# A change to a kernel

A Trainium2 kernel in raw Bass. Each change is traced through the code before it is run; then its result is given, and at the end why.

## The inputs

From the reference program:

~~~python
D_MODEL = 1024
BATCH = 1
SEQ = 256
DEPTH = 1
CHUNK = 64
RWKV_HEAD_DIM = 64
RWKV_WIDTH = D_MODEL
RWKV_HEADS = RWKV_WIDTH // RWKV_HEAD_DIM
CONV_WIDTH = D_MODEL
CONV_KERNEL = 31
DECAY_LORA = D_MODEL // 16
A_LORA = D_MODEL // 16
V_LORA = D_MODEL // 32
G_LORA = D_MODEL // 8
D_FF = -(-8 * D_MODEL // (3 * 256)) * 256
N_IN_COLS = 3 * RWKV_WIDTH + 2 * CONV_WIDTH + 2 * D_MODEL
RMS_EPS = 1e-6
LN_EPS = 1e-5
GN_EPS = 64e-5
DEPTH_2 = 2
N_MIXERS = 2
N_SSD = (DEPTH_2 + 1) // 2
N_FOX = DEPTH_2 // 2
EPS = 1e-6
SSD_EXPAND = 2
SSD_D_INNER = SSD_EXPAND * D_MODEL
SSD_HEAD_DIM = 64
SSD_HEADS = SSD_D_INNER // SSD_HEAD_DIM
SSD_GROUPS = 4
SSD_HPG = SSD_HEADS // SSD_GROUPS
SSD_STATE = 128
SSD_CONV = 4
SSD_CHUNK = 128
SSD_CONV_DIM = SSD_D_INNER + 2 * SSD_GROUPS * SSD_STATE
SSD_IN_DIM = SSD_D_INNER + SSD_CONV_DIM + SSD_HEADS
FOX_HEAD_DIM = 64
FOX_HEADS = D_MODEL // FOX_HEAD_DIM
FOX_D = FOX_HEADS * FOX_HEAD_DIM
FOX_IN_DIM = 4 * FOX_D + FOX_HEADS
def setup_inputs(seed=0):
    out = dict(first_inputs(seed))
    for name, value in second_inputs(seed + 1).items():
        if name != "x":
            out[name + "_2"] = value
    return out
def setup_inputs(seed=0):
    import zlib
    import numpy as np
    out = dict(_drawn_inputs(seed))
    spreads = {}
    factors = {'decay_w1': 4.08,
     'decay_w2': 4.126,
     'k_k': 2.744,
     'gn_b': 8.0,
     'conv_b': 4.208,
     'conv_ln_b': 8.0,
     'mix_norm_g_2': 6.533,
     'ffn_norm_g_2': 8.0,
     'ssd_conv_b_2': 7.052,
     'ssd_d_2': 145.309,
     'ssd_norm_g_2': 8.0,
     'fox_b_f_2': 12.407,
     'fox_q_norm_g_2': 88.845,
     'fox_k_norm_g_2': 34.262,
     'ffn_conv_b_2': 8.0,
     'final_norm_g_2': 22.673}
    for name, (base, spread) in spreads.items():
        noise = np.random.default_rng([zlib.crc32(name.encode()), seed]).standard_normal(out[name].shape)
        drawn = base * np.exp(spread * noise) if base else spread * noise
        out[name] = __import__('jax').numpy.asarray(drawn.astype(out[name].dtype))
    for name, factor in factors.items():
        out[name] = (out[name] * factor).astype(out[name].dtype)
    return out
~~~

## The kernel

This version passes the check below. Parts that the changes do not touch are left out, as marked.

~~~python
from contextlib import ExitStack
import concourse.bass as bass
from concourse import mybir
F32 = mybir.dt.float32
F32R = mybir.dt.float32r
ALU = mybir.AluOpType
ACT = mybir.ActivationFunctionType
AX_X = mybir.AxisListType.X
P = 128
T = 256
D = 1024
KC = D // P
# ... lines 13 to 23 left out
SSD_INNER, SSD_HEADS, SSD_GROUPS, SSD_TAPS = 2048, 32, 4, 4
SSD_Z, SSD_XBC = SSD_INNER // P, (SSD_INNER + 2 * SSD_GROUPS * P) // P
FOX_HEADS = 16
GLU_TAPS = 3
MASKED = -1e30
class Layer:
# ... lines 30 to 33 left out
    def first_k(self, u):
        g = u % self.k_split
        return sum(self.nkc[:g])
# ... lines 37 to 48 left out
def build(nc, a, out, stop=99, dump=None):
    ctx = ExitStack()
    with ctx:
        sems = {}
        def sem(name):
            if name not in sems:
                sems[name] = ctx.enter_context(nc.semaphore(name))
            return sems[name]
# ... lines 57 to 61 left out
        x_res = sb("x_res", [P, KC, T])
        x_hi = sb("x_hi", [P, KC, T], F32R)
        x_lo = sb("x_lo", [P, KC, T], F32R)
# ... lines 65 to 82 left out
        heads_col = sb("heads_col", [SSD_HEADS, 4])
        fox_g = sb("fox_g", [P, 4])
        d_skip = sb("d_skip", [P, SSD_Z])
        par_rows = params_of(a)
        col, n_rows = {}, 0
        for name, n, _ in par_rows:
            col[name] = n_rows
            n_rows += n
        par_tiles = -(-n_rows // P)
        par = sb("par", [P, n_rows])
# ... lines 93 to 105 left out
        x_tok = pj[:, 40:48, :].rearrange("p a b -> p (a b)").rearrange("p (c d) -> p c d", c=2)
        par_tok = pj[:, 48:52, :].rearrange("p a b -> p (a b)")[:, 0:par_tiles * P].rearrange("p (t c) -> p t c", c=P)
# ... lines 108 to 146 left out
        yz_hi = nc.alloc_sbuf_tensor_at("yz_hi", [P, SSD_Z, T], F32R, offset=arena_base + 56 * T * 4)
        yz_lo = nc.alloc_sbuf_tensor_at("yz_lo", [P, SSD_Z, T], F32R, offset=arena_base + 16 * T * 4)
# ... lines 149 to 156 left out
        fox_stat = pj[:, 80, :].rearrange("p (s h) -> p s h", h=FOX_HEADS)
# ... lines 158 to 161 left out
        pb = [ctx.enter_context(nc.psum_tensor(f"pb{i}", [P, 512], F32)) for i in range(8)]
# ... lines 163 to 172 left out
        def k_split(ap, nkc, parts):
            v = ap.rearrange("(k p) n -> p k n", p=P)
            def source(u):
                k0 = sum(nkc[:u % parts])
# ... lines 177 to 182 left out
        L = {}
# ... lines 184 to 193 left out
        layer("rk", cols(w_in, 0), [KC] * 4)
# ... lines 195 to 211 left out
        layer("fox_f", narrow(a["fox_w_in_2"][0], 4 * D, FOX_HEADS), [KC], dmas=(1, 0))
# ... lines 213 to 239 left out
        def units(eng, ly, body, lead=0):
# ... lines 241 to 244 left out
            if pairs:
                with eng.Fori(lead // 2, lead // 2 + pairs) as i:
# ... lines 247 to 257 left out
        def pe_layer(pe, ly, hi, lo, in_ready, in_base, hook=None, after_first=None):
            def body(u, p, last):
                part = u % ly.k_split if isinstance(u, int) else 0
                k0, nk = (ly.first_k(u), ly.nkc[u]) if isinstance(u, int) else (0, KC)
                first, final = part == 0, part == ly.k_split - 1
                group = u // ly.k_split if isinstance(u, int) else u
                for m in range(M_PER_UNIT):
                    pe.wait_ge(sem("w_lo_ready"), ly.item0 + M_PER_UNIT * u + m + 1)
                    if first:
                        pe.wait_ge(sem("evac_done"), ly.evac0 + M_PER_UNIT * group + m + 1)
                    for k in range(nk):
                        if isinstance(u, int) and u < ly.k_split and m == 0:
                            pe.wait_ge(sem(in_ready), in_base + k0 + k + 1)
                        o = pb[m][:, 0:T]
                        pe.matmul(o, w_hi[m][:, k, :], hi[:, k0 + k, :], start=first and k == 0, stop=False)
                        pe.matmul(o, w_hi[m][:, k, :], lo[:, k0 + k, :], start=False, stop=False)
                        mm = pe.matmul(o, w_lo[m][:, k, :], hi[:, k0 + k, :], start=False, stop=final and k == nk - 1)
                    mm.then_inc(sem("block_done"), 1)
                    if after_first and isinstance(u, int) and u == 0 and m == 0:
                        after_first()
                    if hook:
                        hook(u, m)
            units(pe, ly, body, lead=2)
# ... lines 281 to 294 left out
        def ahead(split, eng, ly):
            for m in range(LOOKAHEAD):
                split(eng, ly, 0, 0, m)
        def split_next(split, eng, ly, nxt, u, p, m, last):
            if m + LOOKAHEAD < M_PER_UNIT:
                split(eng, ly, u, p, m + LOOKAHEAD)
            elif not last:
                split(eng, ly, u + 1, (p + 1) % 2, m + LOOKAHEAD - M_PER_UNIT)
            elif nxt:
                split(eng, nxt, 0, 0, m + LOOKAHEAD - M_PER_UNIT)
# ... lines 305 to 317 left out
                        dve.wait_ge(sem("block_done"), ly.item0 + M_PER_UNIT * u + m + 1 + BANKS)
                        out_block(u // ly.k_split if isinstance(u, int) else u, m)
                    if rest_last:
                        split_next(dve_rest, dve, ly, nxt, u, p, m, last)
                    if hook:
                        hook(u, m)
            units(dve, ly, body)
        def par_col(name, i):
            c = col[name]
            return par[:, c + i:c + i + 1] if isinstance(i, int) else par[:, bass.ds(c + i, 1)]
        def tile(base, i):
            return pj[:, base + i, :]
        class Chain:
            def __init__(self, eng, name):
                self.eng, self.sem, self.n = eng, sem(name), 0
            def go(self, ins):
                ins.then_inc(self.sem, 1)
                self.n += 1
            def sync(self):
                self.eng.wait_ge(self.sem, self.n)
            def link(self, ins):
                self.go(ins)
                self.sync()
        X_BASE = {0: 0, 1: 4 * KC, 2: 5 * KC, 3: 6 * KC, 4: 7 * KC, "fox": 8 * KC, 5: 9 * KC}
        RSTD_NORM, RSTD_BRANCH = (1, 3, 5, 6, 7, 8, 9), (2, 4)
        par_dmas = sum(1 + (col[n] + r - 1) // P - col[n] // P for n, r, _ in par_rows)
        NORMS = [("pre_mix_norm", 0), ("pre_ffn_norm", 0), ("mix_norm_g_2", 0), ("ffn_norm_g_2", 0),
                 ("mix_norm_g_2", KC), ("ffn_norm_g_2", KC)]
        block = ctx.enter_context(nc.Block())
        STAGE = {"rk": 1, "v": 2, "lora_in": 2, "lora_out": 2, "ug": 3, "z": 3, "conv_out": 6, "rwkv_out": 6, "w_out": 6,
                 "up0": 7, "down0": 7, "ssd_z": 8, "ssd_xbc": 8, "ssd_dt": 8, "ssd_out": 8, "up1": 9, "down1": 9,
                 "fox_qk": 10, "fox_f": 10, "fox_vg": 10, "fox_out": 10, "up2": 11, "down2": 11}
        @block.sync
        def _(sp):
            sp.dma_start(x_tok, a["x"][0].rearrange("(c p) d -> p c d", p=P)).then_inc(sem("x_loaded"), 16)
            for ly in order:
                if stop < STAGE[ly.name]:
                    break
                s0 = ly.u0 % 2
                if ly.name == "lora_out":
                    for half in range(2):
                        sp.wait_ge(sem(ly.free[half][0][0]), ly.free[half][0][1])
                    flat = raw[s0][:, :, :].rearrange("p k n -> p (k n)")
                    for i, (n, rows) in enumerate((("decay_w2", 64), ("a_2", 64), ("g_2", 128))):
                        sp.dma_start(flat[0:rows, D * i:D * i + D], a[n][0]).then_inc(sem(f"landed{s0}0"), 16)
                    continue
                def body(u, p, last):
                    s = (ly.u0 + p) % 2
                    nk = ly.nkc[u] if isinstance(u, int) else KC
                    for half in range(2):
                        parts = [x for x in ly.sources(u) if x[0].start // HALF == half]
                        if not parts:
                            continue
                        if not isinstance(u, int):
                            sp.wait_ge(sem("w_lo_ready"), ly.item0 + M_PER_UNIT * (u - 2) + M_PER_UNIT // 2 * (half + 1))
                        elif ly.free[half][u]:
                            sp.wait_ge(sem(ly.free[half][u][0]), ly.free[half][u][1])
                        for c, src in parts:
                            sp.dma_start(raw[s][:, 0:nk, c], src).then_inc(sem(f"landed{s}{half}"), 16)
                if ly is order[0]:
                    for u in range(len(ly)):
                        body(u, u % 2, False)
                elif ly.name == "z":
                    for u in range(len(ly)):
                        if u == 3:
                            sp.wait_ge(sem("dve_stages"), INVERSES_MADE)
                            sp.dma_start(sub_out, mt).then_inc(sem("inverse_dma"), 16)
                            sp.wait_ge(sem("inverse_dma"), 16)
                            sp.dma_start(lab_t, sub_out.rearrange("y j t -> j y t")).then_inc(sem("inverse_dma"), 16)
                        body(u, u % 2, False)
                else:
                    units(sp, ly, body)
            if stop < 12:
                sp.wait_ge(sem("small_loaded"), 16 * 9)
                sp.wait_ge(sem("dump_ready"), 1)
                sp.dma_start(dump[0], eval(dump[1], dict(x_res=x_res, pj=pj, sub=sub, slot=slot, lab_t=lab_t, rstd=rstd, mt=mt, bk=bk, R=R, K=K))).then_inc(sem("out_done"), 16)
                sp.wait_ge(sem("out_done"), 16)
                return
            for c in range(2):
                sp.wait_ge(sem("y_tok_ready"), 2 * (c + 1))
                sp.dma_start(out[0, c * P:(c + 1) * P, :], y_tok[:, c, :]).then_inc(sem("out_done"), 16)
            sp.wait_ge(sem("out_done"), 32)
        @block.gpsimd
        def _(pool):
            ch = Chain(pool, "pool_chain")
            go, sync, link = ch.go, ch.sync, ch.link
# ... lines 404 to 409 left out
            for i, e in enumerate((RMS_EPS, LN_EPS, GN_EPS)):
# ... lines 411 to 424 left out
            for b in range(4):
                rows = slice(32 * b, 32 * b + 32)
                link(pool.tensor_copy(g_mask[rows, 0:CHUNK], tri[rows, rows]))
                link(pool.tensor_tensor(g_mask[rows, CHUNK:2 * CHUNK], tri[rows, rows], ident[rows, rows], ALU.subtract))
# ... lines 429 to 432 left out
            def par_tiles_of(name, i):
                c = col[name] + KC * i
                return par[:, c:c + KC].unsqueeze(2).broadcast_to([P, KC, T])
# ... lines 436 to 440 left out
            pool.wait_ge(sem("x_ready"), KC)
            link(pool.tensor_tensor(h, x_res[:, :, :], par_tiles_of("pre_mix_norm", 0), ALU.mult))
            pool.wait_ge(sem("rstd_ready"), RSTD_NORM[0])
            link(pool.tensor_tensor(h, h, rstd[:, :].unsqueeze(1).broadcast_to([P, KC, T]), ALU.mult))
            shift_less(xx, h)
            for i, dst in enumerate((KK, A, G)):
# ... lines 447 to 486 left out
            def silu_tiles(ly, n):
                src = g_tile if n == 0 else c_tile
                def body(u, p, last):
                    for m in range(2):
                        pool.wait_ge(sem("glu_sig"), FC * n + 2 * u + m + 1)
                        pool.tensor_tensor(s_tile[m], s_tile[m], src[m], ALU.mult).then_inc(sem("silu_step"), 1)
# ... lines 493 to 506 left out
            def xbc_silu(u, p, last):
                for m in range(M_PER_UNIT):
                    j = 4 * u + m
                    t = xbc[:, j, :] if isinstance(u, int) else pj[:, bass.ds(SSD_Z + j, 1), :].rearrange("p a b -> p (a b)")
# ... lines 511 to 514 left out
            pool.tensor_tensor(xdt_end.rearrange("p (h d) -> p h d", d=HEAD),
                               xdt[:, 0, :].rearrange("p (h d) -> p h d", d=HEAD),
                               tok_heads[:, 4, :].unsqueeze(2).broadcast_to([P, SSD_HEADS, HEAD]), ALU.mult).then_inc(sem("xdt_end_ready"), 1)
            pool.wait_ge(sem("st_done"), SSD_GROUPS)
            for i in range(16):
                c, hq = divmod(i, 8)
                if i >= 2:
                    pool.wait_ge(sem("bc_done"), i - 1)
                pool.tensor_tensor(seg[i % 2].rearrange("p (h l) -> p h l", l=P), tri[:, :].unsqueeze(1).broadcast_to([P, 4, P]),
                                   tok_heads[:, c, 4 * hq:4 * hq + 4].unsqueeze(2).broadcast_to([P, 4, P]), ALU.mult).then_inc(sem("seg_ready"), 1)
            if stop <= 8:
                return
            silu_tiles(L["up1"], 1)
            if stop <= 9:
                return
            pool.wait_ge(sem("fox_arena_free"), 1)
            link(pool.memset(fox_mask, 0.0))
            link(pool.affine_select(out=fox_mask[:, P:T], in_=fox_mask[:, P:T], compare_op=ALU.is_ge, fill=MASKED,
                                    base=0, pattern=[[-1, P]], channel_multiplier=1))
            pool.nop().then_inc(sem("fox_mask_ready"), 1)
            if stop <= 10:
                return
            silu_tiles(L["up2"], 2)
        @block.scalar
        def _(act):
            ch = Chain(act, "act_chain")
            go, sync, link = ch.go, ch.sync, ch.link
            n = 0
            for name, rows, src in par_rows:
                c0, r0 = col[name], 0
                while r0 < rows:
                    t, p0 = divmod(c0 + r0, P)
                    m = min(rows - r0, P - p0)
                    act.dma_start(par_tok[p0:p0 + m, t, :], src[r0:r0 + m, :]).then_inc(sem("par_loaded"), 16)
                    n += 1
                    r0 += m
            assert n == par_dmas
            for i, name in enumerate(("ssd_dt_bias_2", "ssd_a_log_2")):
                act.dma_start(heads_col[:, i:i + 1], a[name][0].rearrange("(h a) -> h a", a=1)).then_inc(sem("small_loaded"), 16)
            act.dma_start(heads_col[0:FOX_HEADS, 2:3], a["fox_b_f_2"][0].rearrange("(h a) -> h a", a=1)).then_inc(sem("small_loaded"), 16)
            for h in range(2):
                for i, name in enumerate(("fox_q_norm_g_2", "fox_k_norm_g_2")):
                    act.dma_start(fox_g[64 * h:64 * h + 64, i:i + 1], a[name][0].rearrange("(d a) -> d a", a=1)).then_inc(sem("small_loaded"), 16)
                act.dma_start(d_skip[64 * h:64 * h + 64, :],
                              a["ssd_d_2"][0].rearrange("(m t a) -> t a m", t=2, a=1)[h].broadcast_to([64, SSD_Z]), allow_slow_non_contiguous=True).then_inc(sem("small_loaded"), 16)
            def norm_in(n, between=None):
                name, o = NORMS[n]
                for k in range(KC):
                    act.wait_ge(sem("x_ready"), KC * n + k + 1)
                    act.activation(x_hi[:, k, :], x_res[:, k, :], ACT.Copy, scale=par_col(name, o + k)).then_inc(sem("x_hi_ready"), 1)
                if between:
                    between()
                for k in range(KC):
                    act.activation(sub[:, k, :], x_res[:, k, :], ACT.Square).then_inc(sem("sq_ready"), 1)
            def inverse_root(bank):
                link(act.activation(rs[:, :], pb[bank][:, 0:T], ACT.Ln, bias=eps[:, 0:1], scale=1.0 / D))
                act.activation(rstd[:, :], rs[:, :], ACT.Exp, scale=-0.5).then_inc(sem("rstd_ready"), 1)
            def norm_root(n, bank=7):
                act.wait_ge(sem("ssq_done"), n + 1)
                inverse_root(bank)
            act.wait_ge(sem("const_ready"), 1)
            norm_in(0, lambda: ahead(act_head, act, L["rk"]))
            norm_root(0)
            act_layer(act, L["rk"])
            if stop <= 1:
                return
            act.wait_ge(sem("lora1_done"), 1)
            act.activation(lora_w, pb[4][0:64, 0:T], ACT.Tanh).then_inc(sem("lora_mid"), 1)
            act.wait_ge(sem("lora1_done"), 2)
            act.activation(lora_a, pb[5][0:64, 0:T], ACT.Copy).then_inc(sem("lora_mid"), 1)
            act.wait_ge(sem("lora1_done"), 3)
            act.activation(lora_g, pb[6][:, 0:T], ACT.Sigmoid).then_inc(sem("lora_mid"), 1)
            for f, (dst, bias) in enumerate(((W, "decay_w0"), (A, "a_0"), (G, None))):
# ... lines 588 to 693 left out
            for k in range(KC):
                act.wait_ge(sem("mix_in"), k + 1)
                act.activation(x_hi[:, k, :], slot(GATE)[:, k, :], ACT.Copy).then_inc(sem("x_hi_ready"), 1)
# ... lines 697 to 712 left out
            def mixed_head(j):
                act.wait_ge(sem("mix_in"), KC + 1 + j + 1)
                act.activation(x_hi[:, j, :], slot(ZC)[:, j, :], ACT.Copy).then_inc(sem("x_hi_ready"), 1)
# ... lines 716 to 720 left out
            def branch_squares(i, first, tiles):
                for k in tiles:
# ... lines 723 to 738 left out
            def ffn(n, up, down, nxt=None, down_hook=None):
                src = g_tile if n == 0 else c_tile
                def sig(u, m):
# ... lines 742 to 745 left out
                    act.activation(s_tile[m], src[m], ACT.Sigmoid).then_inc(sem("glu_sig"), 1)
# ... lines 747 to 781 left out
            def xbc_hook(u, m):
                def tile_of(j):
                    return xbc[:, j, :] if isinstance(j, int) else pj[:, bass.ds(SSD_Z + j, 1), :].rearrange("p a b -> p (a b)")
# ... lines 785 to 790 left out
            def xbc_sigmoids(u):
                for i in range(M_PER_UNIT):
# ... lines 793 to 795 left out
                    t = xbc[:, j, :] if isinstance(u, int) else pj[:, bass.ds(M_PER_UNIT * (u + SSD_Z // M_PER_UNIT) + i, 1), :].rearrange("p a b -> p (a b)")
# ... lines 797 to 801 left out
            act.wait_ge(sem("small_loaded"), 16 * 9)
            go(act.activation(heads_col[:, 3:4], heads_col[:, 1:2], ACT.Exp))
# ... lines 804 to 825 left out
            for i in range(16):
                c, hq = divmod(i, 8)
# ... lines 828 to 877 left out
            def k_norm(u, m):
                if (u, m) == (0, 0):
                    head_squares(1, k_t, L["fox_qk"].evac1)
                if (u, m) == (0, 2):
                    act.wait_ge(sem("abs_ready"), 2)
                    link(act.activation(dt_e[0:FOX_HEADS, :], dt_e[0:FOX_HEADS, :], ACT.Exp, scale=-1.0))
                    act.activation(dt_e[0:FOX_HEADS, :], dt_e[0:FOX_HEADS, :], ACT.Ln, bias=1.0).then_inc(sem("log_ready"), 1)
# ... lines 885 to 890 left out
            def o_head(k):
                act.wait_ge(sem("o_ready"), k + 1)
                act.activation(x_hi[:, k, :], o_fox[:, k, :], ACT.Copy).then_inc(sem("x_hi_ready"), 1)
            steps = 2 * FOX_HEADS
# ... lines 895 to 917 left out
            for k in range(KC):
                act.wait_ge(sem("x_ready"), KC * 6 + k + 1)
                act.activation(sub[:, k, :], x_res[:, k, :], ACT.Square).then_inc(sem("sq_ready"), 1)
            norm_root(6)
        @block.vector
        def _(dve):
            ch = Chain(dve, "dve_chain")
            go, sync, link = ch.go, ch.sync, ch.link
            stt, tt, ts = dve.scalar_tensor_tensor, dve.tensor_tensor, dve.tensor_scalar
            def halt():
                sync()
                dve.nop().then_inc(sem("dump_ready"), 1)
            def norm_rest(n):
                name, o = NORMS[n]
                for k in range(KC):
                    dve.wait_ge(sem("x_hi_ready"), X_BASE[n] + k + 1)
                    stt(x_lo[:, k, :], x_res[:, k, :], par_col(name, o + k), x_hi[:, k, :].bitcast(F32),
                        ALU.mult, ALU.subtract).then_inc(sem("x_lo_ready"), 1)
            def norm_scale(n):
                dve.wait_ge(sem("rstd_ready"), RSTD_NORM[n])
            def scaled(dst):
                def out_block(u, m):
                    j = M_PER_UNIT * u + m
                    o = dst(j) if isinstance(u, int) else pj[:, bass.ds(j + dst(None), 1), :].rearrange("p a b -> p (a b)")
                    tt(o, pb[m][:, 0:T], rstd[:, :], ALU.mult).then_inc(sem("evac_done"), 1)
# ... lines 943 to 957 stand in the diff
            def shift_less(o, s):
                go(tt(o[:, :, 1:T], s[:, :, 0:T - 1], s[:, :, 1:T], ALU.subtract))
                link(ts(o[:, :, 0:1], s[:, :, 0:1], -1.0, None, ALU.mult))
            dve_layer(dve, L["rk"], scaled(lambda j: tile(0, j)))
            dve.wait_ge(sem("evac_done"), L["rk"].evac1 + BANKS)
            if stop <= 1:
                return halt()
            def lerp(s, i):
                shift_less(mix_tmp, slot(s))
                for k in range(KC):
                    go(stt(slot(s)[:, k, :], mix_tmp[:, k, :], par_col("mu_rkv", KC * i + k), slot(s)[:, k, :], ALU.mult, ALU.add))
                sync()
            lerp(K, 1)
            dve.wait_ge(sem("lora1_done"), 1)
            for k in range(KC):
                go(ts(slot(KK)[:, k, :], slot(K)[:, k, :], par_col("k_k", k), None, ALU.mult))
            sync()
            dve.nop().then_inc(sem("dve_stages"), 1)
            lerp(R, 0)
            dve.wait_ge(sem("lora_ready"), 8)
            for k in range(KC):
                go(ts(rate_tmp[:, k, :], slot(A)[:, k, :], 1.0, par_col("k_a", k), ALU.subtract, ALU.mult))
            sync()
# ... lines 981 to 1018 left out
            def lower_parts():
                sync()
                dve.wait_ge(sem("pool_stages"), R_DECAYED)
                for c in range(NCHUNK):
                    dve.wait_ge(sem("lab_done"), c + 1)
                    dst = lab_t[:, 16 * c:16 * c + 16, :].rearrange("s (m h) t -> s h m t", h=2)
                    for h in range(2):
                        ins = tt(dst[:, h], pb[4 + 2 * h + c % 2][0:CHUNK, 0:T].rearrange("s (m t) -> s m t", t=CHUNK),
                                 g_mask[0:CHUNK, CHUNK:2 * CHUNK].unsqueeze(1).broadcast_to([CHUNK, 8, CHUNK]), ALU.mult)
# ... lines 1028 to 1032 left out
            def substitute(first, last):
                for t in range(first, min(last, CHUNK)):
# ... lines 1035 to 1038 left out
                    link(tt(prod[:, 0:t, 0:t], mt[:, 0:t, 0:t], lt[:, 0:t, t].unsqueeze(1).broadcast_to([P, t, t]), ALU.mult))
# ... lines 1040 to 1083 left out
            def mask_products(c):
# ... lines 1085 to 1087 left out
                for h in range(2):
                    go(tt(g_buf[c % 2][:, h::2, :], pb[h][64:128, :].rearrange("s (m n) -> s m n", n=64),
                          g_mask[64:128, :].unsqueeze(1).broadcast_to([64, 8, 64]), ALU.mult))
# ... lines 1091 to 1093 left out
                tt(v, v, chunk_decay[:, :, c:c + 1].broadcast_to([P, KC, 2 * CHUNK]), ALU.mult).then_inc(sem("bk_scaled"), 1)
            def state_sum(c):
                dve.wait_ge(sem("s_done"), c + 1)
                for h in range(2):
                    rows = slice(64 * h, 64 * h + 64)
                    go(tt(state[rows, :, rows], state[rows, :, rows],
                          pb[6][rows, :].rearrange("k (m v) -> k m v", v=64), ALU.add))
# ... lines 1101 to 1107 left out
            for c in range(NCHUNK):
# ... lines 1109 to 1111 left out
                if c + 1 < NCHUNK:
                    dve.wait_ge(sem("y1_done"), c + 1)
                    go(tt(state, state, chunk_decay[:, :, c:c + 1].broadcast_to([P, KC, P]), ALU.mult))
# ... lines 1115 to 1118 left out
                else:
                    link(tt(cv, cv, rs[:, :].unsqueeze(1).broadcast_to([P, KC, T]), ALU.subtract))
# ... lines 1121 to 1136 left out
            def mix_rest(i, tiles, src, hi, lo):
                for k in tiles:
                    dve.wait_ge(sem("x_hi_ready"), KC * (i + 1) + k + 1)
                    tt(lo[:, k, :], slot(src)[:, k, :], hi[:, k, :].bitcast(F32), ALU.subtract).then_inc(sem("x_lo_ready"), 1)
# ... lines 1141 to 1149 left out
            for k in range(KC):
                dve.wait_ge(sem("ln_sig"), k + 1)
                tt(cv[:, k, :], slot(TMP)[:, k, :], slot(U)[:, k, :], ALU.mult).then_inc(sem("mix_in"), 1)
                if k:
                    mix_rest(0, [k - 1], GATE, x_hi, x_lo)
            mix_rest(0, [KC - 1], GATE, x_hi, x_lo)
# ... lines 1156 to 1182 left out
            def mixed_rests(u, m):
                j = M_PER_UNIT * u + m
                if j >= 2:
                    mix_rest(2, [j - 2], ZC, x_hi, x_lo)
            dve_layer(dve, L["rwkv_out"], gate_rwkv, mixed_rests, nxt=L["w_out"])
            mix_rest(2, range(KC - 2, KC), ZC, x_hi, x_lo)
# ... lines 1189 to 1192 left out
            def post_norm(i, src, name):
                dve.wait_ge(sem("rstd_ready"), RSTD_BRANCH[i])
                n = ch.n
                for k in range(KC + 1):
                    if k < KC:
                        go(stt(tile(src, k), tile(src, k), par_col(name, k), rstd[:, :], ALU.mult, ALU.mult))
                    if k:
                        dve.wait_ge(sem("dve_chain"), n + k)
                        tt(x_res[:, k - 1, :], x_res[:, k - 1, :], tile(src, k - 1), ALU.add).then_inc(sem("x_ready"), 1)
# ... lines 1202 to 1241 left out
            def residual(u, m):
                x = x_res[:, M_PER_UNIT * u + m, :]
                ins = tt(x, x, pb[m][:, 0:T], ALU.add)
                ins.then_inc(sem("x_ready"), 1)
# ... lines 1246 to 1251 left out
            def gain_in(n):
                name, o = NORMS[n]
                for k in range(KC):
                    ts(x_gain[:, k, :], x_res[:, k, :], par_col(name, o + k), None, ALU.mult).then_inc(sem("gain_ready"), 1)
# ... lines 1256 to 1259 left out
            def xbc_tile(j):
                return xbc[:, j, :] if isinstance(j, int) else pj[:, bass.ds(SSD_Z + j, 1), :].rearrange("p a b -> p (a b)")
# ... lines 1262 to 1282 left out
            dve.wait_ge(sem("small_loaded"), 16 * 9)
            link(tt(dt_z, pb[4][0:SSD_HEADS, 0:T], rstd[0:SSD_HEADS, :], ALU.mult))
            link(ts(dt_z, dt_z, heads_col[:, 0:1], None, ALU.add))
# ... lines 1286 to 1288 left out
            link(ts(dt_z, dt, heads_col[:, 3:4], -1.0, ALU.mult, ALU.mult))
# ... lines 1290 to 1292 left out
            for c in range(2):
                dve.wait_ge(sem("cb_done"), c + 1)
                tt(cbm[:, c], pb[6 + c][:, :].rearrange("p (g l) -> p g l", l=P),
                   tri[:, :].unsqueeze(1).broadcast_to([P, SSD_GROUPS, P]), ALU.mult).then_inc(sem("cbm_ready"), 1)
# ... lines 1297 to 1302 left out
            for i in range(8):
                c, b = divmod(i, 4)
                dve.wait_ge(sem("xs_turned"), i + 1)
                tt(xdt[:, c, 512 * b:512 * b + 512].rearrange("p (h d) -> p h d", d=HEAD),
                   pb[6 + i % 2][:, :].rearrange("p (h d) -> p h d", d=HEAD),
                   tok_heads[:, 2 + c, 8 * b:8 * b + 8].unsqueeze(2).broadcast_to([P, 8, HEAD]), ALU.mult).then_inc(sem("xdt_ready"), 1)
# ... lines 1309 to 1317 left out
            for m in range(SSD_Z):
                go(stt(y_ssd[:, m, P:T], xbc[:, m, P:T], d_skip[:, m:m + 1], y_ssd[:, m, P:T], ALU.mult, ALU.add))
# ... lines 1320 to 1326 left out
            for i in range(17):
                if i < 16:
                    c, hq = divmod(i, 8)
                    dve.wait_ge(sem("att_exp"), i + 1)
                    t = att[i % NATT]
                    tt(t, t, cbm[:, c, hq // 2, :].unsqueeze(1).broadcast_to([P, 4, P]), ALU.mult).then_inc(sem("att_ready"), 1)
                if i >= 1:
                    c, hq = divmod(i - 1, 8)
                    dve.wait_ge(sem("y_done"), i)
                    src = pb[2 + (i - 1) % 2][:, 0:T].rearrange("p (m l) -> p m l", l=P)
                    if c == 0:
                        for r in range(2):
                            m = 2 * hq + r
                            ins = stt(y_ssd[:, m, 0:P], xbc[:, m, 0:P], d_skip[:, m:m + 1], src[:, r, :], ALU.mult, ALU.add)
# ... lines 1341 to 1343 left out
                    else:
                        yy = y_ssd[:, 2 * hq:2 * hq + 2, :]
                        tt(yy[:, :, P:T], yy[:, :, P:T], src, ALU.add).then_inc(sem("y_out_ssd"), 1)
# ... lines 1347 to 1351 left out
            for g in range(1, 4):
                yz_norm(g)
                for m in range(4 * g - 4, 4 * g if g < 3 else SSD_Z):
# ... lines 1355 to 1365 left out
            nh = FOX_HEADS
            def norm_head(i):
                t, g = ((q_t, fox_g[:, 2:3]), (k_t, fox_g[:, 1:2]))[i]
                dve.wait_ge(sem("fox_rms"), i + 1)
                stt(t, t, g, tmp2, ALU.mult, ALU.mult).then_inc(sem("qk_ready"), 1)
            def qk_hook(u, m):
                if (u, m) == (0, 0):
                    gain_in(4)
                    go(ts(fox_g[:, 2:3], fox_g[:, 0:1], HEAD ** -0.5, None, ALU.mult))
# ... lines 1375 to 1379 left out
            def vg_hook(u, m):
                if (u, m) == (0, 0):
                    dve.wait_ge(sem("narrow_done"), 2)
                    link(tt(dt_z[0:nh, :], pb[4][0:nh, 0:T], rstd[0:nh, :], ALU.mult))
                    link(ts(dt_z[0:nh, :], dt_z[0:nh, :], heads_col[0:nh, 2:3], None, ALU.add))
# ... lines 1385 to 1404 left out
            def o_rest(k):
                dve.wait_ge(sem("x_hi_ready"), X_BASE["fox"] + k + 1)
                tt(x_lo[:, k, :], o_fox[:, k, :], x_hi[:, k, :].bitcast(F32), ALU.subtract).then_inc(sem("x_lo_ready"), 1)
            steps = 2 * nh
            for i in range(steps + 4):
                if i < steps:
                    h, qc = divmod(i, 2)
# ... lines 1412 to 1417 left out
                if 1 <= i <= steps:
                    h, qc = divmod(i - 1, 2)
                    dve.wait_ge(sem("exp_ready"), i)
                    dve.reciprocal(fox_stat[:, 4 + qc, h:h + 1], fox_stat[:, 2 * qc + 1, h:h + 1]).then_inc(sem("share_ready"), 1)
                if i < steps:
                    h, qc = divmod(i, 2)
# ... lines 1424 to 1447 left out
            dve.wait_ge(sem("x_ready"), KC * 7)
            norm_scale(6)
            for k in range(KC):
                stt(tile(16, k), x_res[:, k, :], par_col("final_norm_g_2", k), rstd[:, :], ALU.mult, ALU.mult).then_inc(sem("y_ready"), 1)
            for i in range(4):
                c, b = divmod(i, 2)
                dve.wait_ge(sem("x_turned"), 4 + i + 1)
                dve.tensor_copy(y_tok[:, c, 512 * b:512 * b + 512], pb[3 + i][:, :]).then_inc(sem("y_tok_ready"), 1)
            if stop <= 11:
                return halt()
        @block.tensor
        def _(pe):
            mm = pe.matmul
            def sum_squares(n, bank=7):
                for k in range(KC):
                    pe.wait_ge(sem("sq_ready"), KC * n + k + 1)
                    ins = mm(pb[bank][:, 0:T], ones[:, :], sub[:, k, :], start=k == 0, stop=k == KC - 1)
                ins.then_inc(sem("ssq_done"), 1)
            def head_sums(src, bank0=4):
                for k in range(KC):
                    ins = mm(pb[bank0 + k // 2][:, T * (k % 2):T * (k % 2) + T], blk[:, :], src[:, k, :], start=True, stop=True)
                return ins
            def feature_sums(o, src):
                for k in range(KC):
                    ins = mm(o, ones[:, :], src[:, k, :], start=k == 0, stop=k == KC - 1)
                return ins
            def turn(o, i):
                n = i.shape[0]
                return pe.transpose(o, i, ident[0:n, 0:n])
# ... lines 1477 to 1494 stand in the diff
            s = L["lora_in"].u0 % 2
            pe.wait_ge(sem(f"landed{s}0"), L["lora_in"].landed[0][0])
            for i, (c, n, src) in enumerate(((0, 64, KK), (64, 64, A), (128, 128, G))):
                pe.wait_ge(sem("lora_x"), i + 1)
                for k in range(KC):
                    ins = mm(pb[4 + i][0:n, 0:T], raw[s][:, k, c:c + n], slot(src)[:, k, :], start=k == 0, stop=k == KC - 1)
                ins.then_inc(sem("lora1_done"), 1)
            s = L["lora_out"].u0 % 2
            pe.wait_ge(sem(f"landed{s}0"), L["lora_out"].landed[0][0])
            w2 = raw[s][:, :, :].rearrange("p k n -> p (k n)")
            for f, (rows, src) in enumerate(((64, lora_w), (64, lora_a), (128, lora_g))):
                pe.wait_ge(sem("lora_mid"), 3)
                for j in range(4):
                    i = 4 * f + j
                    if i >= 3:
                        pe.wait_ge(sem("lora_ready"), i - 2)
                    for m in (2 * j, 2 * j + 1):
                        ins = mm(pb[4 + i % 3][:, T * (m % 2):T * (m % 2) + T], w2[0:rows, D * f + P * m:D * f + P * m + P], src,
                                 start=True, stop=True)
                    ins.then_inc(sem("lora2_done"), 1)
            pe.wait_ge(sem("lora_ready"), 12)
            pe.wait_ge(sem("kk_sq"), 1)
# ... lines 1517 to 1523 left out
            pe_layer(pe, L["v"], x_hi, x_lo, "x_lo_ready", X_BASE[0], bonus_sums)
            def lower_products(u, m):
# ... lines 1526 to 1528 left out
                for c in range(NCHUNK):
                    if c >= 2:
                        pe.wait_ge(sem("lab_ready"), c - 1)
                    for h in range(RWKV_HEADS):
                        k, rows = h // 2, slice(64 * (h % 2), 64 * (h % 2) + 64)
                        ins = mm(pb[4 + 2 * (h % 2) + c % 2][0:CHUNK, CHUNK * k:CHUNK * k + CHUNK], bk[rows, k, c, 1, :],
                                 slot(KK)[rows, k, CHUNK * c:CHUNK * c + CHUNK], start=True, stop=True)
                    ins.then_inc(sem("lab_done"), 1)
            pe_layer(pe, L["ug"], x_hi, x_lo, "x_lo_ready", X_BASE[0], lower_products)
            if stop <= 3:
                return
            def z_blocks(first, last):
                ly = L["z"]
                for j in range(first, min(last, len(ly) * M_PER_UNIT)):
# ... lines 1543 to 1546 left out
                    for k in range(KC):
                        mm(z_bank(j), w_hi[m][:, k, :], x_hi[:, k, :], start=k == 0, stop=False)
                        mm(z_bank(j), w_hi[m][:, k, :], x_lo[:, k, :], start=False, stop=False)
                        ins = mm(z_bank(j), w_lo[m][:, k, :], x_hi[:, k, :], start=False, stop=k == KC - 1)
# ... lines 1551 to 1553 left out
            def chunk_products(c):
# ... lines 1555 to 1560 left out
                for h in range(RWKV_HEADS):
                    m, rows = h // 2, slice(64 * (h % 2), 64 * (h % 2) + 64)
                    ins = mm(pb[h % 2][64:128, 64 * m:64 * m + 64], bk[rows, m, c, :, :].rearrange("p j s -> p (j s)"),
                             pj4[rows, 0:KK + 1:KK, m, t], start=True, stop=True)
                ins.then_inc(sem("g_done"), 1)
                for m in range(KC):
                    ins = turn(pb[2 + m // 4][0:CHUNK, P * (m % 4):P * (m % 4) + P], slot(V)[:, m, t])
                ins.then_inc(sem("v_turned"), 1)
            def chunk_keys(c):
                pe.wait_ge(sem("g_masked"), c + 1)
                pe.wait_ge(sem("bk_scaled"), c + 1)
                for m in range(KC):
                    ins = turn(pb[m // 4][0:64, P * (m % 4):P * (m % 4) + P], bk[:, m, c, :, :].rearrange("p j s -> p (j s)"))
# ... lines 1574 to 1637 left out
            for h in range(RWKV_HEADS):
                m = h // 2
                ins = mm(pb[4 + m // 2][64 * (h % 2):64 * (h % 2) + 64, T * (m % 2):T * (m % 2) + T],
                         ident[0:RWKV_HEADS, h:h + 1].broadcast_to([RWKV_HEADS, 64]), bonus, start=True, stop=True)
# ... lines 1642 to 1648 left out
            pe_layer(pe, L["conv_out"], x_hi, x_lo, "x_lo_ready", KC)
            if stop <= 5:
                return
            pe_layer(pe, L["rwkv_out"], y_hi, y_lo, "x_lo_ready", 2 * KC)
            pe_layer(pe, L["w_out"], x_hi, x_lo, "x_lo_ready", 3 * KC)
# ... lines 1654 to 1661 left out
            pe_layer(pe, L["up0"], x_hi, x_lo, "x_lo_ready", X_BASE[1], after_first=lambda: sum_squares(1))
            pe_layer(pe, L["down0"], act_hi, act_lo, "act_lo_ready", 0)
# ... lines 1664 to 1673 left out
            pe_layer(pe, L["ssd_z"], x_hi, x_lo, "x_lo_ready", X_BASE[2], after_first=lambda: sum_squares(2))
            pe_layer(pe, L["ssd_xbc"], x_hi, x_lo, "x_lo_ready", X_BASE[2])
# ... lines 1676 to 1682 left out
            for g in range(SSD_GROUPS):
                ins = turn(pb[5][:, P * g:P * g + P], xbc[:, 16 + g, 0:P])
            ins.then_inc(sem("b_turned"), 1)
            pe.wait_ge(sem("da_ready"), 1)
            for i, src in enumerate((dt_z[:, 0:P], dt_z[:, P:T], dt[:, 0:P], dt[:, P:T], da_end)):
                ins = turn(pb[4][:, SSD_HEADS * i:SSD_HEADS * i + SSD_HEADS], src)
            ins.then_inc(sem("heads_turned"), 1)
            pe.wait_ge(sem("cbm_ready"), 2)
            for i in range(8):
                c, b = divmod(i, 4)
                if i >= 2:
                    pe.wait_ge(sem("xdt_ready"), i - 1)
                for r in range(4):
                    ins = turn(pb[6 + i % 2][:, P * r:P * r + P], xbc[:, 4 * b + r, P * c:P * c + P])
# ... lines 1697 to 1699 left out
            def on_head(o, h, src):
                return mm(o, ident[0:SSD_HEADS, h:h + 1].broadcast_to([SSD_HEADS, o.shape[0]]), src, start=True, stop=True)
# ... lines 1702 to 1728 left out
            for i in range(17):
                if i < 16:
                    c, hq = divmod(i, 8)
# ... lines 1732 to 1735 left out
                if i >= 1:
                    j = i - 1
                    c, hq = divmod(j, 8)
# ... lines 1739 to 1751 left out
            pe_layer(pe, L["ssd_out"], yz_hi, yz_lo, "yz_lo_ready", 0)
            if stop <= 8:
                return
            pe_layer(pe, L["up1"], x_hi, x_lo, "x_lo_ready", X_BASE[3], after_first=lambda: sum_squares(3))
            pe_layer(pe, L["down1"], act_hi, act_lo, "act_lo_ready", FC * 1)
# ... lines 1757 to 1762 left out
            pe_layer(pe, L["fox_qk"], x_hi, x_lo, "x_lo_ready", X_BASE[4], q_sums, after_first=lambda: sum_squares(4))
            pe.wait_ge(sem("fox_root"), 4)
            narrow_product(L["fox_f"], FOX_HEADS, 2)
            def vg_products(u, m):
# ... lines 1767 to 1770 left out
                if (u, m) == (2, 0):
                    pe.wait_ge(sem("cum_fox"), 1)
                    pe.wait_ge(sem("fox_root"), 8)
                    for c in range(2):
                        ins = turn(pb[4][:, FOX_HEADS * c:FOX_HEADS * c + FOX_HEADS], acs[0:FOX_HEADS, P * c:P * c + P])
                    ins.then_inc(sem("cq_turned"), 1)
                if (u, m) == (2, 3):
                    pe.wait_ge(sem("cq_ready"), 1)
                    for i in range(4):
                        for r in range(4):
                            t = 4 * (i % 2) + r
                            ins = turn(pb[4 + i][:, P * r:P * r + P], v_t[:, t, P * (i // 2):P * (i // 2) + P])
                        ins.then_inc(sem("v_fox_turned"), 1)
            pe_layer(pe, L["fox_vg"], x_hi, x_lo, "x_lo_ready", X_BASE[4], vg_products)
# ... lines 1785 to 1787 left out
            steps = 2 * FOX_HEADS
            for i in range(steps + 4):
                if i < steps:
                    h, qc = divmod(i, 2)
                    m, rows, n = h // 2, slice(64 * (h % 2), 64 * (h % 2) + 64), (qc + 1) * P
# ... lines 1793 to 1795 left out
                    mm(bank[:, 0:n], q_t[rows, m, P * qc:P * qc + P], k_t[rows, m, 0:n], start=True, stop=False)
                    mm(bank[:, 0:n], ident[0:FOX_HEADS, h:h + 1].broadcast_to([FOX_HEADS, P]), cum_neg[0:FOX_HEADS, 0:n],
                       start=False, stop=True).then_inc(sem("score_done"), 1)
                if 3 <= i < steps + 3:
# ... lines 1800 to 1803 left out
                    for b in range(j % 2 + 1):
                        ins = turn(pb[2 + j % 2][:, P * b:P * b + P], sc[j % NS][:, 0, P * b:P * b + P])
                    ins.then_inc(sem("turned"), 1)
                if i >= 4:
                    j = i - 4
                    h, qc = divmod(j, 2)
# ... lines 1810 to 1817 left out
            pe_layer(pe, L["fox_out"], x_hi, x_lo, "x_lo_ready", X_BASE["fox"])
            if stop <= 10:
                return
            pe_layer(pe, L["up2"], x_hi, x_lo, "x_lo_ready", X_BASE[5], after_first=lambda: sum_squares(5))
            pe_layer(pe, L["down2"], act_hi, act_lo, "act_lo_ready", FC * 2)
            sum_squares(6)
            for i in range(4):
                c, b = divmod(i, 2)
                pe.wait_ge(sem("y_ready"), 4 * b + 4)
                for r in range(4):
                    ins = turn(pb[3 + i][:, P * r:P * r + P], tile(16, 4 * b + r)[:, P * c:P * c + P])
                ins.then_inc(sem("x_turned"), 1)
# ... lines 1830 to 1846 left out
~~~

## The check

Each version is built for the chip and then run in the instruction-level simulator with its race detector on. The run must end, and the outputs must be finite and agree with the reference within bounds. A version can fail by a data race, a semaphore race, a deadlock, NaN or inf, wrong values, a read of memory that it has not written, or a refusal by the build. The simulator fills memory that was never written with NaN and refuses most reads of bytes that still belong to an earlier tile.

## Change 1, to the kernel above

~~~diff
--- before.py
+++ after.py
@@ -943,15 +943,14 @@
                 return out_block
             for i in range(BANKS):
                 dve.nop().then_inc(sem("evac_done"), 1)
+            for k in range(KC):
+                dve.wait_ge(sem("x_turned"), k // 2 + 1)
+                dve.tensor_copy(x_res[:, k, :], pb[3 + k // 2][:, T * (k % 2):T * (k % 2) + T]).then_inc(sem("x_ready"), 1)
             for b in range(2):
                 dve.wait_ge(sem("par_turned"), b + 1)
                 n = min(n_rows - 512 * b, 512)
                 go(dve.tensor_copy(par[:, 512 * b:512 * b + n], pb[1 + b][:, 0:n]))
             sync()
-            for k in range(KC):
-                dve.wait_ge(sem("x_turned"), k // 2 + 1)
-                dve.tensor_copy(x_res[:, k, :], pb[3 + k // 2][:, T * (k % 2):T * (k % 2) + T]).then_inc(sem("x_ready"), 1)
-            dve.wait_ge(sem("x_ready"), KC)
             norm_rest(0)
             ahead(dve_rest, dve, L["rk"])
             norm_scale(0)
@@ -1477,18 +1476,18 @@
             for i in range(BANKS):
                 pe.nop().then_inc(sem("block_done"), 1)
             pe.wait_ge(sem("const_ready"), 1)
+            pe.wait_ge(sem("x_loaded"), 16)
+            for k in range(KC):
+                for c in range(2):
+                    ins = turn(pb[3 + k // 2][:, T * (k % 2) + P * c:T * (k % 2) + P * c + P], x_tok[:, c, P * k:P * k + P])
+                if k % 2:
+                    ins.then_inc(sem("x_turned"), 1)
             pe.wait_ge(sem("par_loaded"), 16 * par_dmas)
             for t in range(par_tiles):
                 n = min(P, n_rows - P * t)
                 ins = turn(pb[1 + t // 4][:, P * (t % 4):P * (t % 4) + n], par_tok[0:n, t, :])
                 if t % 4 == 3 or t == par_tiles - 1:
                     ins.then_inc(sem("par_turned"), 1)
-            pe.wait_ge(sem("x_loaded"), 16)
-            for k in range(KC):
-                for c in range(2):
-                    ins = turn(pb[3 + k // 2][:, T * (k % 2) + P * c:T * (k % 2) + P * c + P], x_tok[:, c, P * k:P * k + P])
-                if k % 2:
-                    ins.then_inc(sem("x_turned"), 1)
             pe_layer(pe, L["rk"], x_hi, x_lo, "x_lo_ready", X_BASE[0], after_first=lambda: sum_squares(0))
             if stop <= 1:
                 return
~~~

### Trace

1. The hunks in order.
 - Vector queue: the copies from `pb[3..6]` into `x_res` (wait `x_turned`, increment `x_ready`) move ahead of the copies from `pb[1..2]` into `par` (wait `par_turned`, increment `dve_chain`). The line `dve.wait_ge(sem("x_ready"), KC)` is removed; `sync()` now stands directly before `norm_rest(0)`.
 - Tensor queue: the turns of `x_tok` into `pb[3..6]` (wait `x_loaded`) move ahead of the turns of `par_tok` into `pb[1..2]` (wait `par_loaded`).

2. Tensor order. After `const_ready`, which covers `ident`, the queue waits `x_loaded` 16. The sync engine issues `sp.dma_start(x_tok, ...)` first, with no wait before it. For k=0, c=0,1 write pb[3] columns 0:256; k=1 writes 256:512 and increments `x_turned` to 1; k=7 writes pb[6] and brings it to 4. Then `par_loaded` 16*par_dmas is met by the scalar queue's DMAs, which stand first there with no wait. No cycle appears between the loads and turns.

3. Banks. The x turns use 3 to 6 and the par turns 1 and 2. The vector copy of pb[3] for k=0 waits `x_turned` 1, given after both k=0 and k=1 turns, so Tensor has left pb[3]; k=6 waits for 4. Par copies wait `par_turned` 1 and 2, given at t=3 and t=par_tiles-1. Bank sets are disjoint, so overlap of the par turns with x copies is clean.

4. Does the `rk` layer overwrite banks before the evacuation? `pe_layer` writes `pb[m]` after `w_lo_ready`, `evac_done` and `x_lo_ready`. The first `evac_done` values come from nops, which do not guard the copies. The matmul at k=0 waits for `x_lo_ready` in_base + 1, incremented by `norm_rest(0)`, which follows the par copies and `sync()`. Vector is in-order FIFO, and the par copies are waited through `dve_chain`. The x copies precede them; the first `x_lo_ready` also needs `x_hi_ready` 1 only. With an m=1..3 bank such as pb[3], the first write needs the unit's m=0 done, hence `x_lo_ready` 8, which comes after reading x_res of all k. Ordering holds if those reads are ordered.

5. What did the removed wait close? `dve.wait_ge(sem("x_ready"), KC)` ordered Vector's own writes of `x_res` ahead of `stt(x_lo[:, k, :], x_res[:, k, :], ...)` on the same engine. The Trainium skill's VectorE page says the DRAIN does not make a same-engine read after write safe; a semaphore is needed. Does something else order it? `sync()` waits `dve_chain`, which only the par copies increment up to here; that proves the par copies complete, and with them the x copies, which precede them on Vector's in-order queue. But `norm_rest` also waits `dve.wait_ge(sem("x_hi_ready"), X_BASE[n] + k + 1)`, with X_BASE[0]=0.

6. Who increments `x_hi_ready`? In `norm_in(0)`, Scalar does `act.wait_ge(sem("x_ready"), KC * n + k + 1)`, then reads `x_res[:, k, :]`, then increments. So `x_hi_ready` k+1 implies `x_ready` k+1, which implies the x_res copy k is complete, provided increments come in order from one queue. The copies are the only early `x_ready` increments printed, all from Vector, which completes in FIFO order. So the chain copy k, Scalar k, Vector `stt` k is transitive and closes the read after write.

7. What else did the old order give Scalar? The activation uses `scale=par_col(name, o + k)`, reading `par`. Its printed waits are `const_ready`, then `x_ready` k+1; no wait on `dve_chain` or `par_turned` appears. Before, `x_ready` 1 came after the par copies and `sync()`, so it covered `par`. Now x copy 0 increments `x_ready` before either par copy is issued.

8. Run it: `x_turned` 1, copy 0, `x_ready`=1, and Scalar starts `x_hi[:, 0, :]` with par column `pre_mix_norm`. The par copies are behind eight x copies and behind `par_turned`, itself behind `par_loaded`. Scalar therefore reads `par` unordered with its write. Could `const_ready` cover par? It sits on the Pool side, and Tensor waits for it before making any par turn, so it cannot follow the par copies without a cycle.

9. Pool: `pool.wait_ge(sem("x_ready"), KC)` then reads `par_tiles_of("pre_mix_norm", 0)`. At `x_ready` 8 the par copies may still be pending, a second unordered read. The later `rstd_ready` wait comes after that read.

10. How it shows: `par` was allocated and never written at that time, so its bytes are NaN; the detector sees write and read of `par` on two engines with nothing between. A read ahead of the write would also find those NaN bytes. The fault is certain in ordering on every schedule; the race detector is the natural first report, with a never-written read or NaN as the alternatives, since the value depends on when the loads land. Forecast: a data race on `par` between the Vector copies and Scalar's `norm_in(0)`.

Verdict before the run: it fails with a data race (chance of passing: 4 in 100).

### Result

The version read memory that it had not written, or went out of bounds.

~~~text
RuntimeError: Attempt to read data for sbuf tensor par (id: 37) accessed memory that's uninitialized
~~~

## Trying a fix

Steps 7 to 9 found this fault. The message's `par` (id: 37) is the tensor read by Scalar in `norm_in(0)` or by Pool before its copies; the message does not name the reader. Both need `dve_chain` 2, the count of the two `par` copies.

~~~diff
--- before.py
+++ after.py
@@ -440,4 +440,5 @@
             h, xx = slot(TMP), slot(W)
             pool.wait_ge(sem("x_ready"), KC)
+            pool.wait_ge(sem("dve_chain"), 2)
             link(pool.tensor_tensor(h, x_res[:, :, :], par_tiles_of("pre_mix_norm", 0), ALU.mult))
             pool.wait_ge(sem("rstd_ready"), RSTD_NORM[0])
@@ -574,4 +575,5 @@
                 inverse_root(bank)
             act.wait_ge(sem("const_ready"), 1)
+            act.wait_ge(sem("dve_chain"), 2)
             norm_in(0, lambda: ahead(act_head, act, L["rk"]))
             norm_root(0)
~~~

The two `par` copies are the first `go` calls on Vector, so `dve_chain` 2 proves both complete; later increments follow Vector's `sync()`. Neither copy needs a result of `norm_in(0)`, so no cycle appears. The waits also put Pool's write of `h` after the `par_tok` turns, should they share bytes. Left-out early readers and the dropped `x_ready` wait, replaced through `x_hi_ready`, are the remaining risks, both small. Chance of passing: 91 in 100.

The patched version passed the check.

The run confirms that the two waits on `dve_chain` 2 suffice in the simulator; the patched version was not run on a chip. They cure the fault and keep the x turns and copies first. Scalar's gains and Pool's first product read `par`, so they must in any case follow the copy that holds their columns. Both copies are awaited; whether both are needed rests on where `pre_mix_norm` lies in `par`, which left-out lines decide. No run tested the Pool hunk alone, nor the note on `h` sharing bytes, which is a guess at left-out lines.

## Why change 1 failed

The deciding rule, from the code, is that a semaphore covers only what precedes its increment. Before the change the x copies stood behind the `par` copies and their `sync()`, so `x_ready` vouched for `par` as well, and neither reader needed a wait of its own. The hazard holds on hardware too: the Trainium skill's overview says the engines run in parallel and synchronize only through semaphores, so stale SBUF bytes could become the gain.

The trace in hindsight. Steps 7 to 9 found the cause. Step 10 went wrong with "the race detector is the natural first report": it assumed, unchecked, that the detector reports before the check on unwritten reads. A race report needs both accesses, while a read of unwritten bytes can be refused at the read itself.

The printed order shows which access tends to come first. Scalar is released by copy 0, and the write of `par` follows copies 1 to 7 on the same queue, after a further wait on `par_turned`. Nothing earlier writes `par` in the printed code. The check lists a read of unwritten memory as its own failure, so that was the better forecast, unless Scalar were delayed past the `par` copies by its own DMA issue.

Step 10's "certain in ordering on every schedule" holds for the missing order only; whether the read precedes the write depends on timing. The wait that step 5 examines stays removed in the patched version, whose pass agrees with step 6 that the `x_hi_ready` chain covers it.

To carry over. When a producer's copies move ahead of other writes on its queue, list every buffer that waiters on its semaphore read. If a buffer's only write now follows the increment, no other wait orders the reader after that write, and nothing was written there before, forecast a read of unwritten memory ahead of a race when the reader is likely to arrive first.
